# A change to a kernel

A Trainium2 kernel in Tile. Each change is traced through the code before it is run; then its result is given, and at the end why.

## The inputs

From the reference program:

~~~python
D_MODEL = 1024
BATCH = 1
SEQ = 1024
DEPTH = 1
CHUNK = 64
LEFT_CHUNKS = 8
BAND = LEFT_CHUNKS + 1
ATTN_HEADS = 8
HEAD_DIM = 64
D_ATTN = ATTN_HEADS * HEAD_DIM
MAX_REL = 256
REL_FUTURE = CHUNK - 1
N_REL = REL_FUTURE + MAX_REL + 1
D_SSM = D_MODEL // 2
SSM_GROUP = 16
SSM_GROUPS = D_SSM // SSM_GROUP
SSM_STATE = 64
STEP_MIN = 0.001
STEP_MAX = 0.1
N_BRANCH = 2
D_IN = 3 * D_ATTN + D_SSM + N_BRANCH * D_MODEL
N_GROUPS = 4
EXPERTS_PER_GROUP = 4
N_EXPERTS = N_GROUPS * EXPERTS_PER_GROUP
TOP_K = 2
D_EXPERT = D_MODEL // 4
EPS = 1e-6
NEG_INF = -1e30
kernel_name = 'hybrid_chunk_attn_s5_hmoe'
~~~

The reference program's inputs, by name, type and shape:

~~~text
x: float32 [1, 1024, 1024]
mix_norm_gain: float32 [1, 1024]
w_in: float32 [1, 1024, 4096]
b_gate: float32 [1, 2048]
q_gain: float32 [1, 64]
k_gain: float32 [1, 64]
rel_bias: float32 [1, 8, 320]
ssm_lambda_re: float32 [1, 32, 64]
ssm_lambda_im: float32 [1, 32, 64]
ssm_log_step: float32 [1, 32]
ssm_b_re: float32 [1, 32, 64, 16]
ssm_b_im: float32 [1, 32, 64, 16]
ssm_c_re: float32 [1, 32, 16, 64]
ssm_c_im: float32 [1, 32, 16, 64]
ssm_d: float32 [1, 512]
w_glu: float32 [1, 512, 512]
b_glu: float32 [1, 512]
w_branch: float32 [1, 1024, 1024]
w_out: float32 [1, 1024, 1024]
ffn_norm_gain: float32 [1, 1024]
w_group_router: float32 [1, 1024, 4]
group_bias: float32 [1, 4]
w_expert_router: float32 [1, 1024, 16]
expert_bias: float32 [1, 16]
w_e_gate: float32 [1, 16, 1024, 256]
w_e_up: float32 [1, 16, 1024, 256]
w_e_down: float32 [1, 16, 256, 1024]
~~~

## The kernel

This version passes the check below. Parts that the changes do not touch are left out, as marked.

~~~python
import math
from collections import deque
from contextlib import ExitStack
import concourse.bass as bass
import concourse.tile as tile
from concourse import mybir
from concourse._compat import with_exitstack
F32 = mybir.dt.float32
F32R = mybir.dt.float32r
BF = mybir.dt.bfloat16
I32 = mybir.dt.int32
U32 = mybir.dt.uint32
AF = mybir.ActivationFunctionType
OP = mybir.AluOpType
AX = mybir.AxisListType
T = 1024
D = 1024
KB = 8
EPS = 1e-6
# ... lines 20 to 25 stand in the diff
PRE = (0, 1, 2, 4)
FB, FQ = 4, 2
LIGHT, HEAVY, TAIL = (1, 1, 1), (0, 0, 1), (2, 2, 2)
SHARED = 5
SH = 2
@with_exitstack
def hybrid_layer(ctx, tc, a, out):
    nc = tc.nc
    act, dve, pe, pool, sp = nc.scalar, nc.vector, nc.tensor, nc.gpsimd, nc.sync
    const = ctx.enter_context(tc.tile_pool(name="const", bufs=1))
    main = ctx.enter_context(tc.tile_pool(name="main", bufs=NS))
    dram = ctx.enter_context(tc.tile_pool(name="dram", bufs=1, space=bass.MemoryType.DRAM))
    def s4(shape, dt, name):
        return main.tile(shape, dt, name=name, tag="s4")
    def f(ap):
        return ap.bitcast(F32)
    bg = deque()
    def pump(n=1):
        for _ in range(n):
            while bg:
                try:
                    next(bg[0])
                    break
                except StopIteration:
                    bg.popleft()
    ident = const.tile([128, 128], F32, name="ident")
    iot = const.tile([128, 128], F32, name="iot")
    pool.iota(iot, pattern=[[1, 128]], base=0, channel_multiplier=-1, allow_small_or_imprecise_dtypes=True)
    dve.tensor_scalar(ident, iot, 0.0, None, op0=OP.is_equal)
    nhalf = const.tile([128, 16], F32, name="nhalf")
    dve.memset(nhalf, -0.5)
    gmix = const.tile([128, KB], F32, name="gmix")
    hb = const.tile([128, 16], F32, name="hb")
    hg = const.tile([128, 4], F32, name="hg")
    qg = const.tile([128, 1], F32, name="qg")
    kg = const.tile([128, 1], F32, name="kg")
    small = const.tile([128, 16], F32, name="small")
    ss = const.tile([128, KB], F32, name="ss")
    rs = const.tile([128, KB], F32, name="rs")
    ph0, ph1 = ExitStack(), ExitStack()
    nrm = ph0.enter_context(tc.tile_pool(name="nrm", reuse_waits="tile", bufs=1))
    prm = ph1.enter_context(tc.tile_pool(name="prm", reuse_waits="tile", bufs=1))
    x1 = ph1.enter_context(tc.tile_pool(name="x1", reuse_waits="tile", bufs=NX1))
    ps = ph1.enter_context(tc.tile_pool(name="ps1", reuse_waits="tile", bufs=1, space=bass.MemoryType.PSUM))
    def pst(tag, bufs, n=512, p=128):
        t = ps.tile([128, 512], F32, name=tag, tag=tag, bufs=bufs)
        return t[:p, :n]
    def e4(shape, dt, name):
        return x1.tile(shape, dt, name=name, tag="e4")
    def unit_load(src, c0, name):
        lo = s4([128, KB, 128], F32, name + "r")
        sp.dma_start(lo, src[:, c0:c0 + 128].rearrange("(k p) c -> p k c", p=128))
        return lo
    def split(raw, name, new=None):
        hi = (new or s4)(list(raw.shape), F32R, name + "h")
        lo = (new or s4)(list(raw.shape), F32R, name + "l")
        act.activation(hi, raw, AF.Copy)
        dve.tensor_sub(lo, raw, f(hi))
        return hi, lo
    xt = [s4([128, D], F32, "xt") for _ in range(8)]
# ... lines 86 to 91 left out
    for m in range(1, 4):
        uw_raw.append(unit_load(a["w_in"], 1536 + 128 * m, "uw"))
    hh = [s4([128, T], F32R, "hh") for _ in range(KB)]
    hl = [s4([128, T], F32R, "hl") for _ in range(KB)]
    ub = [s4([128, 8, 128], F32, "ub") for _ in range(4)]
    uw = [None] * 4
    def norm_x(b):
        junk = e4([128, D], F32, "junk")
        act.activation(junk, xt[b], AF.Square, accum_out=ss[:, b:b + 1])
        dve.tensor_scalar(small[:, b:b + 1], ss[:, b:b + 1], 1.0 / D, EPS, op0=OP.mult, op1=OP.add)
        pool.tensor_tensor(rs[:, b:b + 1], small[:, b:b + 1], nhalf[:, :1], op=OP.pow)
        dve.tensor_scalar(xt[b], xt[b], rs[:, b:b + 1], None, op0=OP.mult)
    def x_transpose(p, b, kb):
        pe.transpose(p[:, b % 4 * 128:b % 4 * 128 + 128], xt[b][:, kb * 128:(kb + 1) * 128], ident)
    def h_out(p, half, kb):
        c = slice(512 * half, 512 * half + 512)
        act.activation(hh[kb][:, c], p, AF.Copy, scale=gmix[:, kb:kb + 1])
        dve.scalar_tensor_tensor(hl[kb][:, c], p, gmix[:, kb:kb + 1], f(hh[kb])[:, c],
                                 op0=OP.mult, op1=OP.subtract)
    def u_unit(half, m, step):
        wh, wl = uw[m]
        p = pst("mm", 4)
        for kb in range(KB):
            for n, (w, h) in enumerate(((wh, hh), (wh, hl), (wl, hh))):
                pe.matmul(p, w[:, kb], h[kb][:, 512 * half:512 * half + 512],
                          start=(kb == 0 and n == 0), stop=(kb == 7 and n == 2))
            step(kb)
        act.activation(ub[m][:, :, 64 * half:64 * half + 64], p.rearrange("p (c j) -> p j c", j=8), AF.Copy)
    with tc.manual_schedule():
        ph = [pst(t, n) for t, n in (("mm", 4), ("tr", 2), ("inc", 2)) for _ in range(n)]
# ... lines 122 to 126 left out
        for kb in range(KB):
# ... lines 128 to 163 left out
        step, lam = pt("step"), pt("lam")
# ... lines 165 to 262 left out
    def ssm_e(h):
        sl = slice(8 * h, 8 * h + 8)
# ... lines 265 to 289 left out
    def ssm_coef(q):
        sl = slice(4 * q, 4 * q + 4)
# ... lines 292 to 329 left out
    def ssm_taps(q):
        sl = slice(4 * q, 4 * q + 4)
# ... lines 332 to 349 left out
        sp.dma_start(Uq, bass.AP(tensor=ud[q].tensor, offset=ud[q].offset, ap=[[128, 128], [16384, 8], [1, 128]]))
# ... lines 351 to 353 left out
        sp.dma_start(Tt, bass.AP(tensor=gd[q].tensor, offset=gd[q].offset, ap=[[16, 128], [2048, 8], [1, 128]]))
# ... lines 355 to 366 left out
        act.activation(w, w, AF.Tanh, scale=0.7978845608028654)
# ... lines 368 to 374 left out
        for _ in ssm_e(0):
            pass
        for _ in ssm_coef(0):
# ... lines 378 to 479 left out
        for _ in gel:
# ... lines 481 to 485 left out
    def more():
        if pieces:
            s, k = pieces.popleft()
            t = s4([128, 2, 512], F32, "qr")
            rows = slice(256 * k, 256 * k + 256)
# ... lines 491 to 503 left out
    for _ in range(3):
        more()
    for half, m in ((1, 0), (1, 1), (1, 2), (0, 3), (1, 3)):
# ... lines 507 to 513 left out
    scale = deque()
# ... lines 515 to 519 left out
    def build_pair(p, half, tag="pt"):
# ... lines 521 to 544 left out
    for s in range(3):
# ... lines 546 to 548 left out
        for half in range(2):
# ... lines 550 to 577 left out
            st = nrm.tile([128, 2, 4, 8], F32, name="st", tag="st", bufs=2)
# ... lines 579 to 593 left out
    for _ in first:
# ... lines 595 to 600 left out
    wk = ph2.enter_context(tc.tile_pool(name="wk", reuse_waits="tile", bufs=1))
    ps = ph2.enter_context(tc.tile_pool(name="ps2", reuse_waits="tile", bufs=1, space=bass.MemoryType.PSUM))
# ... lines 603 to 612 left out
    def gates():
        for j, m in enumerate(PRE):
# ... lines 615 to 623 left out
            for half in range(2):
# ... lines 625 to 632 left out
                gt = wk.tile([128, 512], F32, name="gt", tag="gt", bufs=2)
# ... lines 634 to 638 left out
        for _ in range(n):
# ... lines 640 to 649 left out
    SM, PT, OV = {}, {}, {}
# ... lines 651 to 664 left out
    def do_softmax(n):
# ... lines 666 to 669 left out
        sm = wk.tile([128, 4], F32, name="sum", tag="sum", bufs=3)
# ... lines 671 to 682 left out
    def do_tr(n):
# ... lines 684 to 687 left out
        blocks = [(o, k) for o in range(2) for k in range(nk)]
        for c in range(0, 2 * nk, 4):
            part = blocks[c:c + 4]
# ... lines 691 to 695 left out
    def do_pv(n):
# ... lines 697 to 701 left out
        ov = OV[0]
# ... lines 703 to 753 left out
    for _ in gate:
# ... lines 755 to 760 left out
    tp = ph3.enter_context(tc.tile_pool(name="tp", reuse_waits="tile", bufs=1))
    xp = ph3.enter_context(tc.tile_pool(name="xp", reuse_waits="tile", bufs=8))
    ps = ph3.enter_context(tc.tile_pool(name="ps3", reuse_waits="tile", bufs=1, space=bass.MemoryType.PSUM))
    def h512(name):
        return tp.tile([128, 512], F32, name=name, tag=name, bufs=2)
    def x4(shape, dt, name):
        return xp.tile(shape, dt, name=name, tag="x4")
# ... lines 768 to 785 left out
        for kb in range(nk):
# ... lines 787 to 806 left out
        for kb in range(len(wor), len(wor) + n):
            wor.append(x4([128, D], F32, "wor"))
            sp.dma_start(wor[kb], a["w_out"][128 * kb:128 * kb + 128])
    def out_split(n):
        for kb in range(len(woh), len(woh) + n):
            woh.append(s4([128, D], F32R, "woh"))
            wol.append(s4([128, D], F32R, "wol"))
            act.activation(woh[kb], wor[kb], AF.Copy)
            (pool if kb % 2 else dve).tensor_tensor(wol[kb], wor[kb], f(woh[kb]), op=OP.subtract)
    for n, u in enumerate(units):
        if n + 2 < len(units):
            raw[n + 2] = u_load(units[n + 2])
        if n + 1 < len(units):
            spl[n + 1] = u_split(units[n + 1], raw.pop(n + 1))
        for j in range(2):
            v = units[min(n + j, len(units) - 1)]
            if v[0] == "b" and 8 * v[1] + v[2] in PRE and 8 * v[1] + v[2] not in tgs:
                t = x4([128, 2, 512], F32, "tg")
                sp.dma_start(t, gtd[PRE.index(8 * v[1] + v[2])].rearrange("p (x c) -> p x c", x=2))
                tgs[8 * v[1] + v[2]] = [t[:, 0], t[:, 1]]
        if n < 2:
            for q in (2 * n, 2 * n + 1):
                zh.append(s4([128, T], F32R, "zh"))
                zl.append(s4([128, T], F32R, "zl"))
                act.activation(zh[q], Z[q], AF.Copy)
# ... lines 832 to 836 left out
        w = spl.pop(n)
        if u[0] == "u":
            m = u[1]
            p = proj(w, zh, zl, 4)
            ysh.append(s4([128, T], F32R, "ysh"))
            ysl.append(s4([128, T], F32R, "ysl"))
            for half in range(2):
                c = slice(512 * half, 512 * half + 512)
                t = h512("t")
                act.activation(t, p[half], AF.Tanh, scale=0.25, bias=hg[:, m:m + 1])
                dve.scalar_tensor_tensor(t, t, 1.0, Z[m][:, c], op0=OP.add, op1=OP.mult)
                act.activation(ysh[m][:, c], t, AF.Copy, scale=0.25)
                dve.scalar_tensor_tensor(ysl[m][:, c], t, 0.25, f(ysh[m])[:, c], op0=OP.mult, op1=OP.subtract)
        elif u[0] == "g":
            p = proj(w, hh, hl, KB)
            t = x4([128, 2, 512], F32, "tg")
            for half in range(2):
                act.activation(t[:, half], p[half], AF.Tanh, scale=0.5, bias=hb[:, u[1]:u[1] + 1])
            tgs[u[1]] = [t[:, 0], t[:, 1]]
        else:
            m = u[2]
            tg = tgs.pop(8 * u[1] + m)
            if u[1] == 0:
                p = proj(w, yah, yal, 4)
                am[m] = s4([128, T], F32, "am")
                for half in range(2):
                    c = slice(512 * half, 512 * half + 512)
                    dve.scalar_tensor_tensor(am[m][:, c], tg[half], 1.0, p[half], op0=OP.add, op1=OP.mult)
            else:
                p = proj(w, ysh, ysl, 4)
                mh.append(s4([128, T], F32R, "mh"))
                ml.append(s4([128, T], F32R, "ml"))
                for half in range(2):
                    c = slice(512 * half, 512 * half + 512)
                    t = h512("t")
                    dve.scalar_tensor_tensor(t, tg[half], 1.0, p[half], op0=OP.add, op1=OP.mult)
                    (pool if m < 7 else dve).tensor_tensor(t, t, am[m][:, c], op=OP.add)
                    act.activation(mh[m][:, c], t, AF.Copy)
                    dve.tensor_sub(ml[m][:, c], t, f(mh[m])[:, c])
                am.pop(m)
    RAW = {}
    def load_expert(e):
        t1, t2 = [], []
        if isinstance(e, int):
            g, u, d = [a[n][e] for n in ("weg", "weu", "wed")]
        else:
            g, u, d = [a[n][bass.ds(e, 1)].rearrange("o r c -> (o r) c") for n in ("weg", "weu", "wed")]
        for k in range(4):
            t = s4([128, 2, 2, 256], F32, "w1r")
            for i, src in enumerate((g, u)):
                sp.dma_start(t[:, i], src.rearrange("(p k) c -> p k c", k=KB)[:, 2 * k:2 * k + 2])
            t1.append(t)
        for k in range(2):
            t = s4([128, D], F32, "w2r")
            sp.dma_start(t, d[128 * k:128 * k + 128])
            t2.append(t)
        return t1, t2
    out_split(2)
    ph3.close()
    ph4 = ExitStack()
    rt = ph4.enter_context(tc.tile_pool(name="rt", reuse_waits="tile", bufs=1))
    xp = ph4.enter_context(tc.tile_pool(name="xp4", reuse_waits="tile", bufs=7))
    ps = ph4.enter_context(tc.tile_pool(name="ps4", reuse_waits="tile", bufs=1, space=bass.MemoryType.PSUM))
    h2d = dram.tile([T, D], F32, name="h2d")
    def rtile(name, shape, dt=F32, bufs=1):
        return rt.tile(shape, dt, name=name, tag=name, bufs=bufs)
    def byk(t):
        return t.rearrange("p (k q) -> p q k", k=KB)
    def natural(t):
        return t.rearrange("p (q k) -> p q k", k=KB)
    grow = x4([128, D], F32, "grow")
    gnat = x4([128, D], F32, "gnat")
    sp.dma_start(gnat, bass.AP(tensor=a["gffn"].tensor, offset=a["gffn"].offset, ap=[[0, 128], [1, D]]))
    pool.tensor_copy(byk(grow), natural(gnat))
    def regroup(eng, dst, src):
        for d0, s0, n in ((0, 0, 12), (12, 20, 4), (16, 12, 8)):
            eng.tensor_copy(dst[..., d0:d0 + n], src[..., s0:s0 + n])
    rbias, rbias0 = rtile("rbias", [128, 24]), rtile("rbias0", [128, 24])
    sp.dma_start(rbias0, bass.AP(tensor=a["rbias"].tensor, offset=a["rbias"].offset, ap=[[0, 128], [1, 24]]))
    gT = rtile("gT", [128, KB])
    sp.dma_start(gT, a["gffnT"])
    regroup(pool, rbias, rbias0)
    wr, wr0 = rtile("wr", [128, KB, 24]), rtile("wr0", [128, KB, 24])
    sp.dma_start(wr0, a["w_router"])
    regroup(pool, wr, wr0)
    dve.tensor_mul(wr, wr, gT[:, :, None].to_broadcast([128, KB, 24]))
    wrs = rtile("wrs", [128, KB, 48], F32R)
    dve.tensor_copy(wrs[:, :, :24], wr)
    dve.tensor_sub(wrs[:, :, 24:], wr, f(wrs)[:, :, :24])
    i48 = rtile("i48", [128, 24])[:48]
    dve.tensor_add(i48, ident[:48, :24], ident[:48, 24:48])
    i144 = rtile("i144", [128, 144])
    pool.iota(i144, pattern=[[1, 144]], base=0, channel_multiplier=0, allow_small_or_imprecise_dtypes=True)
    thr = rtile("thr", [128, 16])
    dve.memset(thr[:, :8], 191.5)
    dve.memset(thr[:, 8:], 127.5)
    grp = rtile("grp", [128, 4])
    for c, g in enumerate((0, 3, 1, 2)):
        dve.memset(grp[:, c:c + 1], float(g))
    i8 = const.tile([128, 8], F32, name="i8")
    pool.tensor_copy(i8, i144[:, :8])
    num = const.tile([128, 16], F32, name="num")
# ... lines 939 to 944 stand in the diff
    pool.iota(eoff, pattern=[[1152, 16]], base=0, channel_multiplier=0, allow_small_or_imprecise_dtypes=True)
    dve.tensor_add(thr, thr, eoff)
    tok1 = rtile("tok1", [128, 8])
    pool.iota(tok1, pattern=[[128, 8]], base=1, channel_multiplier=1, allow_small_or_imprecise_dtypes=True)
    tri = rtile("tri", [128, 128], BF)
    dve.tensor_scalar(tri, iot, 0.0, None, op0=OP.is_gt)
    ones = rtile("ones", [128, 128], BF)
    dve.memset(ones, 1.0)
    cum = rtile("cum", [128, 16], BF)
    dve.tensor_scalar(cum, eoff, 1.0 / 128, None, op0=OP.mult)
    slot = ps.tile([128, 432], F32, name="slot", tag="slot", bufs=1)
    sq2, rs2 = rtile("sq2", [128, 16]), rtile("rs2", [128, 8])
    X1, X1T, LG, CH = {}, {}, {}, {}
    def x1_transpose(b, hf):
        if b >= 6 and hf == 0:
            X1T[b] = x4([128, KB, 128], F32, "x1T")
        if b < 6 and b % 2 == 0:
            X1T[b, hf] = [s4([128, 4, 256], F32R, n) for n in ("x1h", "x1l")]
        p = pst("tr", 2)
        for i in range(4):
            kb = 4 * hf + i
            pe.transpose(p[:, 128 * i:128 * i + 128], X1[b][:, 128 * kb:128 * kb + 128], ident)
        if b >= 6:
            act.activation(X1T[b][:, 4 * hf:4 * hf + 4].rearrange("p k c -> p (k c)"), p, AF.Copy)
            return
        hi, lo = [t[:, :, 128 * (b % 2):128 * (b % 2) + 128] for t in X1T[b - b % 2, hf]]
        p = p.rearrange("p (k c) -> p k c", k=4)
        act.activation(hi, p, AF.Copy)
        dve.tensor_sub(lo, p, f(hi))
    def logits(b, hf):
        if hf == 0:
            LG[b] = pst("lg", 2)
        for kb in range(4 * hf, 4 * hf + 4):
            pe.matmul(LG[b][:, :24], X1T[b][:, kb], wr[:, kb], start=(kb == 0), stop=(kb == 7))
    def pair_logits(b, hf):
        if hf == 0:
            LG[b, 0] = pst("lg", 2, n=256, p=48)
        g = LG[b, 0]
        hi, lo = X1T.pop((b, hf))
        for k in range(4):
            w = wrs[:, 4 * hf + k]
            pe.matmul(g, w, hi[:, k], start=(hf + k == 0), stop=False, skip_group_check=True)
            pe.matmul(g[:24], w[:, :24], lo[:, k], start=False, stop=(hf == 1 and k == 3), skip_group_check=True)
        if hf:
            t = LG[b, 1] = rtile("lgT", [128, 256])[:48]
            act.activation(t, LG.pop((b, 0)), AF.Copy)
    def pair_sum(b):
        t = LG.pop((b, 1))
        g = pst("lg", 2)
        for i in range(2):
            pe.matmul(g[:, 64 * i:64 * i + 24], t[:, 128 * i:128 * i + 128], i48, start=True, stop=True)
            LG[b + i] = g[:, 64 * i:64 * i + 64]
    def choose(b):
        X1T.pop(b, None)
        lg = rtile("lg", [128, 24], bufs=2)
        w = rtile("w", [128, 64], bufs=2)
        ix = rtile("ix", [128, 16], U32, bufs=2)
# ... lines 1002 to 1006 left out
        dve.scalar_tensor_tensor(lg, LG[b][:, :24], rs2[:, b:b + 1], rbias, op0=OP.mult, op1=OP.add)
# ... lines 1008 to 1019 left out
        last = act.activation(e2, dm, AF.Exp)
        OH = rtile("OH", [128, 2, 16], bufs=2)
        dve.tensor_tensor(OH, i144[:, None, :16].to_broadcast([128, 2, 16]),
                          ei[:, :, None].to_broadcast([128, 2, 16]), op=OP.is_equal)
        mk = rtile("mk", [128, 16], BF, bufs=2)
        dve.tensor_add(mk, OH[:, 0], OH[:, 1])
        dve.tensor_scalar(w1, e2, 1.0, gs, op0=OP.add, op1=OP.mult)
        dve.reciprocal(wk2[:, 0:1], w1)
        dve.tensor_mul(wk2[:, 1:2], wk2[:, 0:1], e2)
        wx = rtile("wx", [128, 2, 2], F32R, bufs=2)
        dve.tensor_scalar(wx[:, 0], wk2, 0.5, None, op0=OP.mult)
        dve.scalar_tensor_tensor(wx[:, 1], wk2, 0.5, f(wx)[:, 0], op0=OP.mult, op1=OP.subtract)
        CH[b] = (OH, mk, f(wx))
# ... lines 1033 to 1039 stand in the diff
        up, rk = rk[:, :16], rk[:, 16:]
# ... lines 1041 to 1046 stand in the diff
        dve.tensor_reduce(lin[:, 0:2], t2, AX.X, OP.add)
        dve.tensor_scalar(lin[:, 2:4], lin[:, 0:2], 1.0 / 128, -0.498, op0=OP.mult, op1=OP.add)
        dve.tensor_scalar(lin[:, 2:4], lin[:, 2:4], MAGIC, MAGIC, op0=OP.add, op1=OP.subtract)
        dve.scalar_tensor_tensor(lin[:, 4:6], lin[:, 2:4], -128.0, lin[:, 0:2], op0=OP.mult, op1=OP.add)
        LR = []
        for kx in range(2):
            L = rtile("L", [128, 128], F32R, bufs=4)
            R = rtile("R", [128, 3, 144], F32R, bufs=4)
            (pool if b < 6 else dve).tensor_scalar(L, i144[:, :128], lin[:, 4 + kx:5 + kx], None, op0=OP.is_equal)
            for j, v in enumerate((tok1[:, b:b + 1], wx[:, 0, kx:kx + 1], wx[:, 1, kx:kx + 1])):
                dve.tensor_scalar(R[:, j], i144, lin[:, 2 + kx:3 + kx], v, op0=OP.is_equal, op1=OP.mult)
            LR.append((L, R))
        CH[b] = LR
    def slots(b):
        for kx, (L, R) in enumerate(CH.pop(b)):
            pe.matmul(slot, L, R.rearrange("p a c -> p (a c)"), start=(b == 0 and kx == 0),
                      stop=(b == 7 and kx == 1), skip_group_check=True)
    def norm(b):
        dve.tensor_scalar(small[:, b:b + 1], sq2[:, 2 * b:2 * b + 1], sq2[:, 2 * b + 1:2 * b + 2], 1.0 / D,
                          op0=OP.add, op1=OP.mult)
        dve.tensor_scalar(small[:, b:b + 1], small[:, b:b + 1], EPS, None, op0=OP.add)
        pool.tensor_tensor(rs2[:, b:b + 1], small[:, b:b + 1], nhalf[:, :1], op=OP.pow)
    def h2_store(b):
# ... lines 1070 to 1077 stand in the diff
        tsl = slice(128 * b, 128 * b + 128)
        for half in range(2):
            c = slice(512 * half, 512 * half + 512)
            p = pst("mm", 3)
            for kb in range(KB):
                pe.matmul(p, mh[kb][:, tsl], woh[kb][:, c], start=(kb == 0), stop=False)
                pe.matmul(p, mh[kb][:, tsl], wol[kb][:, c], start=False, stop=False)
                pe.matmul(p, ml[kb][:, tsl], woh[kb][:, c], start=False, stop=(kb == 7))
                step = (half, kb)
                if step == (0, 3) and b:
                    x1_transpose(b - 1, 1)
                if step == (0, 6) and b:
# ... lines 1090 to 1092 left out
                    h2_store(b - 1)
                if step == (1, 4):
                    x1_transpose(b, 0)
                if b >= 2 and b % 2 == 0:
                    if step in ((0, 5), (0, 7)):
                        pair_logits(b - 2, kb // 6)
                    if step == (1, 1):
                        pair_sum(b - 2)
                        choose(b - 2)
                        choose(b - 1)
                    if step == (1, 6):
                        place(b - 2)
                if b >= 3 and b % 2:
                    if step == (0, 1):
                        slots(b - 3)
# ... lines 1108 to 1113 stand in the diff
                    logits(b, 0)
# ... lines 1115 to 1121 stand in the diff
            for t in xg:
# ... lines 1123 to 1174 stand in the diff
    dve.tensor_reduce(tab[:, :, :14], prod, AX.X, OP.add)
    for x in range(2):
        v = prod[:, x].rearrange("p (h q) e -> p h q e", h=2)[:, :, :SHARED - 1]
# ... lines 1178 to 1188 stand in the diff
            c = 7 * (p // 8) + p % 8 - 1
            NUM[p] = nc.values_load(whoi[0:1, c:c + 1], engines=[mybir.EngineType.SP], min_val=0, max_val=15,
                                    skip_runtime_bounds_check_because="a sum of one of the numbers 1 to 15")
        return NUM[p]
    WT = {}
    def split_expert(e):
        WT[e] = ([], [])
        for i, t in enumerate(RAW[e][0]):
            WT[e][0].append(split(t, "w1"))
            yield
# ... lines 1199 to 1229 stand in the diff
        both = len(tiles[n][0]) == 2
        hi = s4([128, KB, 128], F32 if both else F32R, "xT" if both else "xh")
        lo = None if both else sm.tile([128, KB, 128], F32R, name="xl", tag="xl", bufs=3)
        for hf in range(2):
            p = pst("tr", 2)
            for i in range(4):
                kb = 4 * hf + i
                pe.transpose(p[:, 128 * i:128 * i + 128], xg[n % 3][:, 128 * kb:128 * kb + 128], ident)
            c = hi[:, 4 * hf:4 * hf + 4].rearrange("p k c -> p (k c)")
            act.activation(c, p, AF.Copy)
            if lo is not None:
                dve.tensor_sub(lo[:, 4 * hf:4 * hf + 4].rearrange("p k c -> p (k c)"), p, f(c))
        XT[n] = (hi, lo)
    def gate_up(n, mid, step):
        es, _, gcol = tiles[n]
        hi, lo = XT.pop(n)
        p = pst("h", 2)
        pv = p.rearrange("p (g c) -> p g c", g=2)
        for kb in range(KB):
            if lo is None:
                for i, e in enumerate(es):
                    c = slice(64 * i, 64 * i + 64)
                    pe.matmul(pv[c], hi[:, kb, c], RAW[e][0][kb // 2][:, :, kb % 2], start=(kb == 0), stop=(kb == 7))
            else:
                wh, wl = [t[:, :, kb % 2] for t in WT[es[0]][0][kb // 2]]
                pe.matmul(pv, hi[:, kb], wh, start=(kb == 0), stop=False)
                pe.matmul(pv, hi[:, kb], wl, start=False, stop=False)
                pe.matmul(pv, lo[:, kb], wh, start=False, stop=(kb == 7))
            if kb == 3:
                mid()
            if kb % 2:
                step()
        t = sm.tile([128, 512], F32, name="sil", tag="sil", bufs=2)
        act.activation(t[:, :256], p[:, :256], AF.Tanh, scale=0.5)
        dve.scalar_tensor_tensor(t[:, :256], t[:, :256], 1.0, p[:, :256], op0=OP.add, op1=OP.mult)
        dve.scalar_tensor_tensor(t[:, 256:], t[:, :256], gcol, p[:, 256:], op0=OP.mult, op1=OP.mult)
        HID[n] = t
    def hid_t(n):
        both = len(tiles[n][0]) == 2
        t = HID.pop(n)
        p = pst("ht", 1, n=256)
        for i in range(2):
            pe.transpose(p[:, 128 * i:128 * i + 128], t[:, 256 + 128 * i:384 + 128 * i], ident)
        hi = sm.tile([128, 256], F32 if both else F32R, name="hif" if both else "hih",
                     tag="hif" if both else "hih", bufs=1 if both else 2)
        lo = None
        act.activation(hi, p, AF.Copy)
        if not both:
            lo = sm.tile([128, 256], F32R, name="hil", tag="hil", bufs=2)
            dve.tensor_sub(lo, p, f(hi))
        HID[n] = (hi, lo)
    def down(n, step):
        es = tiles[n][0]
        hi, lo = HID.pop(n)
        for half in range(2):
            c = slice(512 * half, 512 * half + 512)
            p = pst("y", 2)
            for k in range(2):
                ks = slice(128 * k, 128 * k + 128)
                if lo is None:
                    for i, e in enumerate(es):
                        pe.matmul(p[64 * i:64 * i + 64], hi[:, 128 * k + 64 * i:128 * k + 64 * i + 64],
                                  RAW[e][1][k][:, c], start=(k == 0), stop=(k == 1))
                else:
                    wh, wl = WT[es[0]][1][k]
                    pe.matmul(p, hi[:, ks], wh[:, c], start=(k == 0), stop=False)
                    pe.matmul(p, hi[:, ks], wl[:, c], start=False, stop=False)
                    pe.matmul(p, lo[:, ks], wh[:, c], start=False, stop=(k == 1))
            dve.tensor_add(og[n % 3][:, c], p, og[n % 3][:, c])
            step()
# ... lines 1300 to 1341 stand in the diff
    ph5.close()
# ... lines 1343 to 1348 stand in the diff
    dve.scalar_tensor_tensor(over, took, -64.0, cnt, op0=OP.mult, op1=OP.add)
    dve.tensor_scalar(over, over, 128.5, None, op0=OP.is_gt)
    dve.tensor_scalar(cols, cnt, 1.0 / 128, 127.5 / 128, op0=OP.mult, op1=OP.add)
    dve.tensor_scalar(cols, cols, MAGIC, MAGIC, op0=OP.add, op1=OP.subtract)
    dve.tensor_mul(cols, cols, over)
    most = ov.tile([128, 1], F32, name="most")
    dve.tensor_reduce(most, cols, AX.X, OP.max)
    cnti = ov.tile([128, 17], I32, name="cnti")
    dve.tensor_copy(cnti[:, :16], cols)
    dve.tensor_copy(cnti[:, 16:], most)
    idx, tel = ov.tile([128, 144], I32, name="idx"), ov.tile([128, 144], F32, name="tel")
    dve.tensor_scalar(tel, sl[:, :144], 0.0, 4096.0, op0=OP.is_equal, op1=OP.mult)
    telv = tel.rearrange("p (e c) -> p e c", c=9)[:, :, 1]
    dve.scalar_tensor_tensor(telv, took, 4096.0, telv, op0=OP.mult, op1=OP.add)
    dve.scalar_tensor_tensor(idx, sl[:, :144], -1.0, tel, op0=OP.add, op1=OP.add)
    idd = dram.tile([128, 144], I32, name="idd")
    ghd = dram.tile([128, 144], F32, name="ghd")
    sp.dma_start(idd, idx)
    sp.dma_start(ghd, sl[:, 144:288])
    most = nc.values_load(cnti[0:1, 16:17], min_val=0, max_val=9)
    with tc.If(most > 1):
        for e in range(16):
            mine = nc.values_load(cnti[0:1, e:e + 1], min_val=0, max_val=9)
            with tc.If(mine > 1):
                t1, t2 = load_expert((0, 1, 2, 3, 12, 13, 14, 15, 4, 5, 6, 7, 8, 9, 10, 11)[e])
                with tc.For_i(1, mine) as j:
                    xo = sm.tile([128, D], F32, name="xo")
                    yo = sm.tile([128, D], F32, name="yo")
                    io = sm.tile([128, 1], I32, name="io")
                    go = sm.tile([128, 1], F32, name="go")
                    sp.dma_start(io, idd[:, bass.ds(j + 9 * e, 1)])
                    sp.dma_start(go, ghd[:, bass.ds(j + 9 * e, 1)])
                    dve.memset(xo, 0.0)
                    dve.memset(yo, 0.0)
                    off = bass.IndirectOffsetOnAxis(ap=io[:, :1], axis=0)
                    pool.indirect_dma_start(out=xo, out_offset=None, in_=h2d, in_offset=off,
                                            bounds_check=T - 1, oob_is_err=False)
                    pool.indirect_dma_start(out=yo, out_offset=None, in_=out, in_offset=off,
                                            bounds_check=T - 1, oob_is_err=False)
                    xT = s4([128, KB, 128], F32, "xT")
                    for hf in range(2):
                        p = pst("tr", 2)
                        for i in range(4):
                            kb = 4 * hf + i
                            pe.transpose(p[:, 128 * i:128 * i + 128], xo[:, 128 * kb:128 * kb + 128], ident)
                        act.activation(xT[:, 4 * hf:4 * hf + 4].rearrange("p k c -> p (k c)"), p, AF.Copy)
                    p = pst("h", 1)
                    for kb in range(KB):
                        pe.matmul(p.rearrange("p (g c) -> p g c", g=2), xT[:, kb], t1[kb // 2][:, :, kb % 2], start=(kb == 0), stop=(kb == 7))
                    t = sm.tile([128, 512], F32, name="so")
                    act.activation(t[:, :256], p[:, :256], AF.Tanh, scale=0.5)
                    dve.scalar_tensor_tensor(t[:, :256], t[:, :256], 1.0, p[:, :256], op0=OP.add, op1=OP.mult)
                    dve.scalar_tensor_tensor(t[:, 256:], t[:, :256], go, p[:, 256:], op0=OP.mult, op1=OP.mult)
                    p = pst("tr", 2, n=256)
                    for i in range(2):
                        pe.transpose(p[:, 128 * i:128 * i + 128], t[:, 256 + 128 * i:384 + 128 * i], ident)
                    ht = sm.tile([128, 256], F32, name="ho")
                    act.activation(ht, p, AF.Copy)
                    for half in range(2):
                        c = slice(512 * half, 512 * half + 512)
                        p = pst("y", 2)
# ... lines 1410 to 1412 left out
                    pool.indirect_dma_start(out=out, out_offset=off, in_=yo, in_offset=None,
                                            bounds_check=T - 1, oob_is_err=False)
    ph6.close()
def _layout(i):
# ... lines 1417 to 1426 left out
    o = {
        "x": g("x"),
        "gmix": g("mix_norm_gain").reshape(8, 128).T,
        "w_in": g("w_in"),
        "bgate": g("b_gate").reshape(16, 128).T,
# ... lines 1432 to 1443 left out
        "bglu": swap(g("b_glu")[:, None]).reshape(4, 128).T,
        "w_glu": swap(swap(g("w_glu")).T).T,
# ... lines 1446 to 1472 left out
~~~

## The check

Each version is built for the chip and then run in the instruction-level simulator with its race detector on. The run must end, and the outputs must be finite and agree with the reference within bounds. A version can fail by a data race, a semaphore race, a deadlock, NaN or inf, wrong values, a read of memory that it has not written, or a refusal by the build. The simulator fills memory that was never written with NaN and refuses most reads of bytes that still belong to an earlier tile. Tile gives a tile its slot at its first write; tiles of one tag take their slots in the order in which the code first writes them, while other ready work may be reordered; a deadlock over slots is found when the kernel is built.

## Change 1, to the kernel above

~~~diff
--- before.py
+++ after.py
@@ -20,6 +20,7 @@
 BIG = 1e30
 NS = 40
 NX1 = 7
+EARLY = 6
 LB = 6
 XB = 6
 AH = 3
@@ -939,6 +940,8 @@
     pool.tensor_copy(num, i144[:, :16])
     pool.tensor_scalar(num[:, 4:8], num[:, 4:8], 8.0, None, op0=OP.add)
     pool.tensor_scalar(num[:, 8:], num[:, 8:], 4.0, None, op0=OP.subtract)
+    full = rtile("full", [128, 2])
+    dve.tensor_scalar(full, i144[:, 0:16:8], 1152.0, 128.0, op0=OP.mult, op1=OP.add)
     kofs = rtile("kofs", [128, 16])
     pool.tensor_scalar(kofs, i144[:, :16], -9217.0, None, op0=OP.mult)
     eoff = rtile("eoff", [128, 16])
@@ -1033,7 +1036,8 @@
         return last
     def place(b):
         OH, mk, wx = CH.pop(b)
-        r = LG.pop(b)[:, 32:48]
+        LG_ = LG.pop(b)
+        r = LG_[:, 32:48]
         pe.matmul(r, tri, mk, start=True, stop=False, skip_group_check=True)
         pe.matmul(r, ones, cum, start=False, stop=True, skip_group_check=True)
         rk = rtile("rk", [128, 32], bufs=2)
@@ -1041,6 +1045,12 @@
         dve.tensor_tensor(up, r, thr, op=OP.is_gt)
         dve.scalar_tensor_tensor(rk, up, 64.0, r, op0=OP.mult, op1=OP.add)
         dve.tensor_add(cum, cum, mk)
+        if b == EARLY - 1:
+            n2 = LG_[:, 48:50]
+            pe.matmul(n2, ones, cum[:, 0:16:8], start=True, stop=True, skip_group_check=True)
+            bump = rtile("bump", [128, 2])
+            dve.scalar_tensor_tensor(bump[:1], n2[:1], -1.0, full[:1], op0=OP.mult, op1=OP.add)
+            dve.scalar_tensor_tensor(cum[:1, 0:16:8], bump[:1], 0.0, cum[:1, 0:16:8], op0=OP.max, op1=OP.add)
         t2 = rtile("t2", [128, 2, 16], bufs=2)
         lin = rtile("lin", [128, 6], bufs=2)
         dve.tensor_mul(t2, OH, rk[:, None, :].to_broadcast([128, 2, 16]))
@@ -1070,8 +1080,79 @@
         h2 = x4([128, D], F32, "h2")
         act.activation(byk(h2), natural(X1[b]), AF.Copy, scale=rs2[:, b:b + 1])
         pool.tensor_tensor(h2, h2, grow, op=OP.mult)
-        sp.dma_start(h2d[128 * b:128 * b + 128], h2)
+        st = sp.dma_start(h2d[128 * b:128 * b + 128], h2)
         X1.pop(b)
+        if b >= EARLY:
+            for g in gathers:
+                tc.declare_no_dep(st.ins, g.ins, reason="rows of later blocks")
+    ide = const.tile([128, 2], I32, name="ide")
+    ghe = const.tile([128, 2], F32, name="ghe")
+    gathers = []
+    def early_tables():
+        te, tg = rtile("tee", [128, 2]), rtile("tge", [128, 2])
+        v = slot.rearrange("p (x e c) -> p x e c", x=3, c=9)[:, :, 0:16:8, 0]
+        dve.tensor_scalar(te, v[:, 0], 0.0, 4096.0, op0=OP.is_equal, op1=OP.mult)
+        dve.scalar_tensor_tensor(ide, v[:, 0], -1.0, te, op0=OP.add, op1=OP.add)
+        for i in range(2):
+            gathers.append(pool.indirect_dma_start(
+                out=xg[i], out_offset=None, in_=h2d,
+                in_offset=bass.IndirectOffsetOnAxis(ap=ide[:, i:i + 1], axis=0),
+                bounds_check=T - 1, oob_is_err=False))
+        dve.tensor_copy(tg, v[:, 1])
+        dve.tensor_add(ghe, tg, v[:, 2])
+    XE, HE_, OG = {}, {}, {}
+    acc = []
+    def access(ps_, ins):
+        for other, o in acc:
+            if other != ps_ and not any(x // 8 == y // 8 and x != y for x in other for y in ps_):
+                tc.declare_no_dep(ins.ins, o.ins, reason="other rows of the output")
+        acc.append((ps_, ins))
+    def early_xpose(i):
+        XE[i] = (s4 if i else x4)([128, KB, 128], F32, "xT")
+        for hf in range(2):
+            p = pst("tr", 2)
+            for j in range(4):
+                kb = 4 * hf + j
+                pe.transpose(p[:, 128 * j:128 * j + 128], xg[i][:, 128 * kb:128 * kb + 128], ident)
+            act.activation(XE[i][:, 4 * hf:4 * hf + 4].rearrange("p k c -> p (k c)"), p, AF.Copy)
+    def early_gate_up(i):
+        w = RAW[8 * i][0]
+        x = XE.pop(i)
+        p = pst("mm", 3)
+        for kb in range(KB):
+            pe.matmul(p.rearrange("p (g c) -> p g c", g=2), x[:, kb], w[kb // 2][:, :, kb % 2],
+                      start=(kb == 0), stop=(kb == 7))
+        t = rtile("sile", [128, 512], bufs=2)
+        act.activation(t[:, :256], p[:, :256], AF.Tanh, scale=0.5)
+        dve.scalar_tensor_tensor(t[:, :256], t[:, :256], 1.0, p[:, :256], op0=OP.add, op1=OP.mult)
+        dve.scalar_tensor_tensor(t[:, 256:], t[:, :256], ghe[:, i:i + 1], p[:, 256:], op0=OP.mult, op1=OP.mult)
+        HE_[i] = t
+    def early_hid_t(i):
+        t = HE_.pop(i)
+        p = pst("tr", 2, n=256)
+        for j in range(2):
+            pe.transpose(p[:, 128 * j:128 * j + 128], t[:, 256 + 128 * j:384 + 128 * j], ident)
+        HE_[i] = rtile("hife", [128, 256], bufs=2)
+        act.activation(HE_[i], p, AF.Copy)
+    def early_out(i):
+        OG[i] = s4([128, D], F32, "oge")
+        pool.memset(OG[i], 0.0)
+        g = pool.indirect_dma_start(out=OG[i], out_offset=None, in_=out,
+                                    in_offset=bass.IndirectOffsetOnAxis(ap=ide[:, i:i + 1], axis=0),
+                                    bounds_check=T - 1, oob_is_err=False)
+        tc.declare_no_dep(g.ins, xstore.ins, reason="rows of later blocks")
+        access((8 * i,), g)
+    def early_down(i):
+        h = HE_.pop(i)
+        for half in range(2):
+            c = slice(512 * half, 512 * half + 512)
+            p = pst("mm", 3)
+            for k in range(2):
+                pe.matmul(p, h[:, 128 * k:128 * k + 128], RAW[8 * i][1][k][:, c], start=(k == 0), stop=(k == 1))
+            dve.tensor_add(OG[i][:, c], p, OG[i][:, c])
+        access((8 * i,), pool.indirect_dma_start(
+            out=out, out_offset=bass.IndirectOffsetOnAxis(ap=ide[:, i:i + 1], axis=0),
+            in_=OG[i], in_offset=None, bounds_check=T - 1, oob_is_err=False))
     for b in range(8):
         xr = X1[b] = x4([128, D], F32, "xr")
         sp.dma_start(xr, a["x"][128 * b:128 * b + 128])
@@ -1108,6 +1189,10 @@
                         place(b - 2)
                     if step == (0, 5):
                         slots(b - 2)
+                        if b == 7:
+                            early_tables()
+                if b == 7 and step == (1, 6):
+                    early_xpose(0)
                 if step == (1, 5) and b == 7:
                     place(6)
                 if step == (1, 7) and b >= 6:
@@ -1115,7 +1200,7 @@
             dve.scalar_tensor_tensor(xr[:, c], p, 0.5, xr[:, c], op0=OP.mult, op1=OP.add)
             junk = pst("tr", 2)
             act.activation(junk, xr[:, c], AF.Square, accum_out=sq2[:, 2 * b + half:2 * b + half + 1])
-        sp.dma_start(out[128 * b:128 * b + 128], xr)
+        xstore = sp.dma_start(out[128 * b:128 * b + 128], xr)
         norm(b)
         if b == XB:
             xg = [s4([128, D], F32, "xg") for _ in range(2)]
@@ -1123,52 +1208,51 @@
                 pool.memset(t, 0.0)
         if b == LB:
             RAW[0] = load_expert(0)
+    RAW[8] = load_expert(4)
+    for i in range(2):
+        early_out(i)
     x1_transpose(7, 1)
     logits(7, 1)
+    early_gate_up(0)
     slots(6)
     last_act = choose(7)
+    early_xpose(1)
     place(7)
-    slots(7)
-    h2_store(7)
-    sl = const.tile([128, 432], F32, name="sl")
-    id0 = const.tile([128, 3], I32, name="id0")
-    gh0 = const.tile([128, 3], F32, name="gh0")
-    tx, te = rtile("tx", [128, 3]), rtile("te", [128, 3])
-    dve.tensor_scalar(te[:, :1], slot[:, :1], 0.0, 4096.0, op0=OP.is_equal, op1=OP.mult)
-    dve.scalar_tensor_tensor(id0[:, :1], slot[:, :1], -1.0, te[:, :1], op0=OP.add, op1=OP.add)
-    dve.tensor_copy(sl, slot)
-    dve.tensor_add(tx[:, 1:2], sl[:, 1:2], sl[:, 73:74])
-    dve.tensor_copy(tx[:, 2:3], sl[:, 72:73])
-    dve.tensor_scalar(te[:, 1:], tx[:, 1:], 0.0, 4096.0, op0=OP.is_equal, op1=OP.mult)
-    last_dve = dve.scalar_tensor_tensor(id0[:, 1:], tx[:, 1:], -1.0, te[:, 1:], op0=OP.add, op1=OP.add)
     cntp = pst("lg", 2)
     pe.matmul(cntp[:, :16], ones, cum, start=True, stop=True)
-    key = const.tile([128, 16], F32, name="key")
+    key = rtile("key", [128, 16])
     cnt = const.tile([128, 16], F32, name="cnt")
     dve.scalar_tensor_tensor(key, cntp[:, :16], 8.0, kofs, op0=OP.mult, op1=OP.add)
-    dve.tensor_sub(cnt, cntp[:, :16], eoff)
-    ph4.close()
-    ov = ctx.enter_context(tc.tile_pool(name="ovt", reuse_waits="tile", bufs=1))
-    rank = ov.tile([128, 2, 7], F32, name="rank")
-    ph5 = ExitStack()
-    sm = ph5.enter_context(tc.tile_pool(name="sm", reuse_waits="tile", bufs=1))
-    ps = ph5.enter_context(tc.tile_pool(name="ps5", reuse_waits="tile", bufs=1, space=bass.MemoryType.PSUM))
-    og = [sm.tile([128, D], F32, name=f"og{i}") for i in range(3)]
     key3 = key.rearrange("p (h e) -> p h e", h=2)[:, :, 1:]
     HE = [128, 2, 7, 7]
-    gt, OHP = sm.tile(HE, F32, name="gt"), sm.tile(HE, F32, name="OHP")
+    gt, OHP = rtile("gt", HE), rtile("OHP", HE)
+    rank = const.tile([128, 2, 7], F32, name="rank")
     dve.tensor_tensor(gt, key3[:, :, None, :].to_broadcast(HE), key3[:, :, :, None].to_broadcast(HE), op=OP.is_gt)
     dve.tensor_reduce(rank, gt, AX.X, OP.add)
     dve.tensor_tensor(OHP, rank[:, :, None, :].to_broadcast(HE), i8[:, None, :7, None].to_broadcast(HE), op=OP.is_equal)
     num3 = num.rearrange("p (h e) -> p h e", h=2)[:, :, 1:]
-    who, whoi = sm.tile([128, 14], F32, name="who"), sm.tile([128, 14], I32, name="whoi")
+    who, whoi = rtile("who", [128, 14]), const.tile([128, 14], I32, name="whoi")
     dve.tensor_mul(gt[:1], OHP[:1], num3[:1, :, None, :].to_broadcast([1, 2, 7, 7]))
     dve.tensor_reduce(who[:1], gt[:1].rearrange("p h q e -> p (h q) e"), AX.X, OP.add)
     dve.tensor_copy(whoi[:1], who[:1])
-    dve.tensor_add(sl[:, 144:288], sl[:, 144:288], sl[:, 288:])
+    dve.tensor_sub(cnt, cntp[:, :16], eoff)
+    slots(7)
+    h2_store(7)
+    early_hid_t(0)
+    early_gate_up(1)
+    early_down(0)
+    sl = const.tile([128, 288], F32, name="sl")
+    id0 = const.tile([128, 1], I32, name="id0")
+    gh0 = const.tile([128, 1], F32, name="gh0")
+    tx, te = rtile("tx", [128, 1]), rtile("te", [128, 1])
+    dve.tensor_copy(sl, slot[:, :288])
+    dve.tensor_add(tx, sl[:, 1:2], sl[:, 73:74])
+    dve.tensor_scalar(te, tx, 0.0, 4096.0, op0=OP.is_equal, op1=OP.mult)
+    last_dve = dve.scalar_tensor_tensor(id0, tx, -1.0, te, op0=OP.add, op1=OP.add)
+    dve.tensor_add(sl[:, 144:], sl[:, 144:], slot[:, 288:])
     slv = sl[:, :288].rearrange("p (x h e c) -> p x h e c", x=2, h=2, c=9)
-    prod, part = sm.tile([128, 2, 14, 7], F32, name="prod"), sm.tile([128, 2, 2, SHARED - 1], F32, name="part")
-    tab = sm.tile([128, 2, 13 + SHARED], F32, name="tab")
+    prod, part = rtile("prod", [128, 2, 14, 7]), rtile("part", [128, 2, 2, SHARED - 1])
+    tab = const.tile([128, 2, 13 + SHARED], F32, name="tab")
     for x in range(2):
         dve.tensor_mul(prod[:, x].rearrange("p (h q) e -> p h q e", h=2), OHP,
                        slv[:, x, :, None, 1:, 0].to_broadcast(HE))
@@ -1178,11 +1262,17 @@
         dve.tensor_mul(v, OHP[:, :, :SHARED - 1], slv[:, x, :, None, 1:, 1].to_broadcast([128, 2, SHARED - 1, 7]))
         dve.tensor_reduce(part[:, x], v, AX.X, OP.add)
     dve.tensor_add(tab[:, :, 14:], part[:, :, 0], part[:, :, 1])
-    idp, tep = sm.tile([128, 13 + SHARED], I32, name="idp"), sm.tile([128, 13 + SHARED], F32, name="tep")
+    idp, tep = const.tile([128, 13 + SHARED], I32, name="idp"), rtile("tep", [128, 13 + SHARED])
     dve.tensor_scalar(tep, tab[:, 0], 0.0, 4096.0, op0=OP.is_equal, op1=OP.mult)
     dve.scalar_tensor_tensor(idp, tab[:, 0], -1.0, tep, op0=OP.add, op1=OP.add)
-    dve.tensor_copy(gh0[:, 0::2], slv[:, 1, :, 0, 0])
-    dve.tensor_add(gh0[:, 1:2], sl[:, 145:146], sl[:, 217:218])
+    dve.tensor_add(gh0, sl[:, 145:146], sl[:, 217:218])
+    early_hid_t(1)
+    early_down(1)
+    ph4.close()
+    ph5 = ExitStack()
+    sm = ph5.enter_context(tc.tile_pool(name="sm", reuse_waits="tile", bufs=1))
+    ps = ph5.enter_context(tc.tile_pool(name="ps5", reuse_waits="tile", bufs=1, space=bass.MemoryType.PSUM))
+    og = [sm.tile([128, D], F32, name=f"og{i}") for i in range(3)]
     NUM = {0: 0, 8: 4}
     def number(p):
         if p not in NUM:
@@ -1199,31 +1289,24 @@
         for t in RAW[e][1]:
             WT[e][1].append(split(t, "w2"))
             yield
-    tiles = [((p,), id0[:, c:c + 1], gh0[:, c:c + 1]) if len(p_) == 1 else (p_, id0[:, c:c + 1], gh0[:, c:c + 1])
-             for c, p_ in enumerate(((0,), (0, 8), (8,))) for p in p_[:1]]
+    tiles = [None, None, ((0, 8), id0, gh0)]
     JS = [0, 5, 1, 6, 2, 7, 3, 4]
     for j in JS[1:]:
         for p_, c in (((j,), j - 1), ((j, 8 + j), 13 + j), ((8 + j,), 6 + j)):
             if len(p_) == 1 or j < SHARED:
                 tiles.append((p_, idp[:, c:c + 1], tab[:, 1, c:c + 1]))
     XT, HID = {}, {}
-    acc = []
     def gather(n):
         return pool.indirect_dma_start(out=xg[n % 3], out_offset=None, in_=h2d,
                                 in_offset=bass.IndirectOffsetOnAxis(ap=tiles[n][1], axis=0),
                                 bounds_check=T - 1, oob_is_err=False)
-    def access(n, ins):
-        for m, o in acc:
-            if m != n and not any(x // 8 == y // 8 and x != y for x in tiles[m][0] for y in tiles[n][0]):
-                tc.declare_no_dep(ins.ins, o.ins, reason="other rows of the output")
-        acc.append((n, ins))
     def gather_out(n):
-        access(n, pool.indirect_dma_start(
+        access(tiles[n][0], pool.indirect_dma_start(
             out=og[n % 3], out_offset=None, in_=out,
             in_offset=bass.IndirectOffsetOnAxis(ap=tiles[n][1], axis=0),
             bounds_check=T - 1, oob_is_err=False))
     def scatter(n):
-        access(n, pool.indirect_dma_start(
+        access(tiles[n][0], pool.indirect_dma_start(
             out=out, out_offset=bass.IndirectOffsetOnAxis(ap=tiles[n][1], axis=0),
             in_=og[n % 3], in_offset=None, bounds_check=T - 1, oob_is_err=False))
     def xpose(n):
@@ -1300,42 +1383,35 @@
         scatter(n)
     NT = len(tiles)
     seq = [p for j in JS for p in (j, 8 + j)]
-    for p in seq[:2]:
-        if p not in RAW:
-            RAW[p] = load_expert(number(p))
+    for p in seq[2:4]:
+        RAW[p] = load_expert(number(p))
     xg.append(s4([128, D], F32, "xg"))
-    gather(0)
-    last = gather(1)
+    pool.memset(xg[2], 0.0)
+    gather(2)
+    last = gather(3)
     with tc.issue_after(last.ins):
-        for t in xg[2:] + og:
+        for t in og:
             pool.memset(t, 0.0)
     with tc.issue_after(last_act.ins), tc.issue_after(last_dve.ins):
-        parts = split_expert(seq[0])
-        for _ in range(4):
-            next(parts)
-        xpose(0)
-        for _ in parts:
-            pass
-    for n in range(NT + 1):
+        xpose(2)
+    for n in range(2, NT + 1):
         if n < NT:
             es = tiles[n][0]
             i = seq.index(es[-1])
             alone = len(es) == 1
             if alone and i + 2 < 16:
                 RAW[seq[i + 2]] = load_expert(number(seq[i + 2]))
-            if not alone:
-                bg.append(split_expert(es[1]))
-            elif i + 1 < 16 and not (i % 2 == 0 and es[0] < SHARED):
-                bg.append(split_expert(seq[i + 1]))
+            if n + 1 < NT and len(tiles[n + 1][0]) == 1:
+                bg.append(split_expert(tiles[n + 1][0][0]))
             if n + 2 < NT:
                 gather(n + 2)
             gather_out(n)
             if n + 1 < NT:
                 xpose(n + 1)
-            gate_up(n, (lambda: hid_t(n - 1)) if n else (lambda: None), pump)
+            gate_up(n, (lambda: hid_t(n - 1)) if n > 2 else (lambda: None), pump)
         else:
             hid_t(n - 1)
-        if n:
+        if n > 2:
             down(n - 1, pump)
         while bg:
             pump()
@@ -1343,6 +1419,7 @@
     ph6 = ExitStack()
     sm = ph6.enter_context(tc.tile_pool(name="ov", reuse_waits="tile", bufs=1))
     ps = ph6.enter_context(tc.tile_pool(name="ps6", reuse_waits="tile", bufs=1, space=bass.MemoryType.PSUM))
+    ov = sm
     took, over, cols = [ov.tile([128, 16], F32, name=n) for n in ("took", "over", "cols")]
     dve.tensor_scalar(took.rearrange("p (h e) -> p h e", h=2)[:, :, 1:], rank, SHARED - 1.5, None, op0=OP.is_lt)
     dve.memset(took.rearrange("p (h e) -> p h e", h=2)[:, :, :1], 1.0)
~~~

### Trace

**Step 1. The diff, hunk by hunk.**
- `EARLY = 6`.
- `full`: new rt tile [128,2] from `i144[:, 0:16:8]`.
- `place`: keeps the whole `LG_`. At b=5 it adds a PSUM matmul into `LG_[:, 48:50]` and raises `cum[:1, 0:16:8]` by `bump`.
- `h2_store`: dependency waivers against `gathers`. New const tiles `ide`, `ghe`. New functions `early_*` with rt tags `tee`, `tge`, `sile` (bufs 2) and `hife` (bufs 2), one x4 tile, s4 tiles, and PSUM tags `mm` and `tr`.
- b loop: `early_tables()` at b=7 (0,5), `early_xpose(0)` at (1,6), `xstore` named.
- After the loop: expert 4 is loaded, two early tiles run, and `key`, `gt`, `OHP`, `who`, `prod`, `part`, `tep` move into rt. `rank`, `whoi`, `tab`, `idp` move to const. `sl` shrinks to 288 columns. Pool `ovt` goes.
- Tile list starts at n=2. `access` takes the pair. Preloads, memsets and splits change. `ov = sm` in ph6.

**Step 2. Does the bump keep later tokens out of the early tables?** `cum` starts at `eoff/128`, that is 9e, and the ones-matmul multiplies by 128, giving 1152e. `full` is [128, 9344], the end of column 0 for indices 0 and 8. `bump = full - n2` is 128 minus the count, and `op0=OP.max` with 0.0 clips it. Block 5 reads `r` before the bump, so only blocks 6 and 7 move. The largest value in row 0 of `cum` is about 72+6+128 = 206, exact in bf16 below 256. Indices and values agree.

**Step 3. Is `LG_[:, 48:50]` inside its tile?** `pair_sum` stores `g[:, 64 * i:64 * i + 64]`, so b=5 has 64 columns. The start flag clears the bank's bits, but the group in `r` has already stopped and data are kept. In bounds.

**Step 4. Are the waived orders true?** The gathers come at b=7 (0,5), after `slots(5)`. Their ids name tokens of blocks 0 to 5 only. `h2_store(6)` comes at (0,6) and writes rows 768 to 895, `h2_store(7)` rows 896 to 1023. Ids of empty slots are -1+4096 = 4095, dropped by `bounds_check=T - 1`. For the output, `xstore` is block 7's store, again disjoint. The stores of blocks 0 to 6 keep their dependency.

**Step 5. Who writes `xg`, `RAW[8]` and `NUM` first?** `xg` is created and memset at b=6, before the gathers. `RAW[8] = load_expert(4)` matches `num[8]` = 8-4 = 4. `xg[2]` and `og` have memsets before use. `ov` is assigned before `took`. Every new name has a writer.

**Step 6. Do s4 slots suffice (40)?** At the end of b=6: mh, ml, woh, wol 32, xg 2, RAW[0] 6, exactly 40. RAW[8] waits for the block-7 matmuls, which precede it and need none of it. At n=3: two w2 pairs 4, RAW[13] 6, WT[5] 12, RAW[1] 6, xg 3, xh 2 = 33. Splitting four w1 tiles adds 4 plus a transient 1: 38. Under 40.

**Step 7. Does the SBUF still hold everything while ph4 is open?** The diff puts two double-buffered tiles into `rt`, so the sum is formed per partition, tiles rounded to 32 B.

Large pools: main 40 × 4096 = 163840; xp4 7 × 4096 = 28672. Together 192512.

Const, before: ident 512, iot 512, nhalf 64, gmix 32, hb 64, hg 32, qg 32, kg 32, small 64, ss 32, rs 32, i8 32, num 64 = 1504. Then sl 1728, id0 32, gh0 32, key 64, cnt 64 = 1920. Total 3424.

rt, before, printed tiles: rbias pair 192, gT 32, wr and wr0 1536, wrs 1536, i48 96, i144 576, thr 64, grp 32, kofs 64, eoff 64, tok1 32, tri 256, ones 256, cum 32, sq2 64, rs2 32: 4864. lgT 1024, lg 192, w 512, ix 128, OH 256, mk 64, wx 64, rk 256, t2 256, lin 64: 2816. L 4 × 512 = 2048, R 4 × 1728 = 6912: 8960. tx and te 64. Total 16704.

Sum before: 192512 + 3424 + 16704 = 212640.

**Step 8. Against what limit?** The Trainium skill's SBUF page gives 224 KiB active and about 208 KiB usable once the 16 KiB descriptor scratch is taken out: 212992 bytes. The kernel issues indirect DMAs from `pool`, so that ring is in use. The earlier version fits with 352 bytes to spare, consistent with its passing and with pool counts cut to fit.

**Step 9. The same sum after the change.** Const: 1504 + ide 32, ghe 32, sl 1152, id0 32, gh0 32, cnt 64, rank 64, whoi 64, tab 160, idp 96 = 3232, down 192.

rt additions: full, bump, tee, tge 128; sile 2 × 2048 = 4096; hife 2 × 1024 = 2048; key 64; gt 416 and OHP 416; who 64; prod 800; part 64; tep 96. Sum 8192. New rt: 16704 + 8192 = 24896.

Sum after: 192512 + 3232 + 24896 = 220640, against 212992: 7648 bytes over. Does anything shrink to pay? `NS = 40` and `bufs=7` for xp4 are unchanged. The `ovt` and `sm` pools opened only after `ph4.close()`, so moving their tiles relieves nothing here. Left-out lines could only add tiles. Nothing printed closes the gap; even `sile` and `hife` alone (6144) exceed the old slack.

**Step 10. Remaining places.** x4 at b=7 (1,6): grow, xr7, h2 of block 6, x1T of block 7, XE[0], perhaps x1T of block 6, at most 6 of 7. Splits: each n that precedes a lone tile splits its expert, whose RAW is loaded (5 and 13 up front, then i+2). `sl[:, 144:]` and `slot[:, 288:]` are both 144 wide. No PSUM tag is added. These close.

**Step 11. Weighing.** The logic of the early tiles holds in the printed lines. The space overrun is met first, at build, on every schedule: ph4's pools need 220640 bytes of about 212992. The remaining doubt is whether the builder's real limit sits above 208 KiB. The forecast is a refusal for lack of SBUF space.

Verdict before the run: the build refuses it (chance of passing: 17 in 100).

### Result

The version was refused by the build.

~~~text
ValueError: Not enough space for pool "xp4" with 28 kb per partition, max_allocated=0 in MemoryType.SB. There was 20.375 kb per partition left
  Pool allocated at kernel.py:899
  line 1547, in kernel: hybrid_layer(tc, a, out)
~~~

## Why change 1 failed

Another version passed the same check. Against the failing version (the hunks that bear on the fault; 5 others are left out):

~~~diff
--- before.py
+++ after.py
@@ -912,12 +912,12 @@
     def regroup(eng, dst, src):
         for d0, s0, n in ((0, 0, 12), (12, 20, 4), (16, 12, 8)):
             eng.tensor_copy(dst[..., d0:d0 + n], src[..., s0:s0 + n])
-    rbias, rbias0 = rtile("rbias", [128, 24]), rtile("rbias0", [128, 24])
+    rbias, rbias0 = rtile("rbias", [128, 24]), x4([128, 24], F32, "rbias0")
     sp.dma_start(rbias0, bass.AP(tensor=a["rbias"].tensor, offset=a["rbias"].offset, ap=[[0, 128], [1, 24]]))
     gT = rtile("gT", [128, KB])
     sp.dma_start(gT, a["gffnT"])
     regroup(pool, rbias, rbias0)
-    wr, wr0 = rtile("wr", [128, KB, 24]), rtile("wr0", [128, KB, 24])
+    wr, wr0 = rtile("wr", [128, KB, 24]), x4([128, KB, 24], F32, "wr0")
     sp.dma_start(wr0, a["w_router"])
     regroup(pool, wr, wr0)
     dve.tensor_mul(wr, wr, gT[:, :, None].to_broadcast([128, KB, 24]))
@@ -1122,25 +1118,25 @@
         for kb in range(KB):
             pe.matmul(p.rearrange("p (g c) -> p g c", g=2), x[:, kb], w[kb // 2][:, :, kb % 2],
                       start=(kb == 0), stop=(kb == 7))
-        t = rtile("sile", [128, 512], bufs=2)
+        sh = s4([128, 768], F32, "sile")
+        t = sh[:, :512]
         act.activation(t[:, :256], p[:, :256], AF.Tanh, scale=0.5)
         dve.scalar_tensor_tensor(t[:, :256], t[:, :256], 1.0, p[:, :256], op0=OP.add, op1=OP.mult)
         dve.scalar_tensor_tensor(t[:, 256:], t[:, :256], ghe[:, i:i + 1], p[:, 256:], op0=OP.mult, op1=OP.mult)
-        HE_[i] = t
+        HE_[i] = t, sh[:, 512:]
     def early_hid_t(i):
-        t = HE_.pop(i)
+        t, h = HE_.pop(i)
         p = pst("tr", 2, n=256)
         for j in range(2):
             pe.transpose(p[:, 128 * j:128 * j + 128], t[:, 256 + 128 * j:384 + 128 * j], ident)
-        HE_[i] = rtile("hife", [128, 256], bufs=2)
-        act.activation(HE_[i], p, AF.Copy)
+        HE_[i] = h
+        act.activation(h, p, AF.Copy)
     def early_out(i):
         OG[i] = s4([128, D], F32, "oge")
         pool.memset(OG[i], 0.0)
-        g = pool.indirect_dma_start(out=OG[i], out_offset=None, in_=out,
+        g = pool.indirect_dma_start(out=OG[i], out_offset=None, in_=out[:128 * EARLY],
                                     in_offset=bass.IndirectOffsetOnAxis(ap=ide[:, i:i + 1], axis=0),
-                                    bounds_check=T - 1, oob_is_err=False)
-        tc.declare_no_dep(g.ins, xstore.ins, reason="rows of later blocks")
+                                    bounds_check=128 * EARLY - 1, oob_is_err=False)
         access((8 * i,), g)
     def early_down(i):
         h = HE_.pop(i)
@@ -1225,7 +1221,9 @@
     dve.scalar_tensor_tensor(key, cntp[:, :16], 8.0, kofs, op0=OP.mult, op1=OP.add)
     key3 = key.rearrange("p (h e) -> p h e", h=2)[:, :, 1:]
     HE = [128, 2, 7, 7]
-    gt, OHP = rtile("gt", HE), rtile("OHP", HE)
+    gt, OHP, prod = [t.rearrange("p (h q e) -> p h q e", h=2, q=7) if t.shape[1] == 98 else
+                     t.rearrange("p (x q e) -> p x q e", x=2, q=14) for t in
+                     (lambda t: (t[:, :98], t[:, 98:196], t[:, 256:452]))(s4([128, 452], F32, "rank"))]
     rank = const.tile([128, 2, 7], F32, name="rank")
     dve.tensor_tensor(gt, key3[:, :, None, :].to_broadcast(HE), key3[:, :, :, None].to_broadcast(HE), op=OP.is_gt)
     dve.tensor_reduce(rank, gt, AX.X, OP.add)
@@ -1251,7 +1249,7 @@
     last_dve = dve.scalar_tensor_tensor(id0, tx, -1.0, te, op0=OP.add, op1=OP.add)
     dve.tensor_add(sl[:, 144:], sl[:, 144:], slot[:, 288:])
     slv = sl[:, :288].rearrange("p (x h e c) -> p x h e c", x=2, h=2, c=9)
-    prod, part = rtile("prod", [128, 2, 14, 7]), rtile("part", [128, 2, 2, SHARED - 1])
+    part = rtile("part", [128, 2, 2, SHARED - 1])
     tab = const.tile([128, 2, 13 + SHARED], F32, name="tab")
     for x in range(2):
         dve.tensor_mul(prod[:, x].rearrange("p (h q) e -> p h q e", h=2), OHP,
~~~

While ph4 is open, `main`, `const`, `rt` and `xp4` must all fit in a partition. `xp4` needs 7 × 4096 = 28672 bytes (28 kb), and the message leaves 20.375 kb = 20864 bytes: 7808 short.

The change adds 8192 bytes to `rt`: `sile` 2 × 2048 and `hife` 2 × 1024 (6144), `prod` 800, `gt` and `OHP` 832, and small tiles 416. The smaller `sl` outweighs the additions to `const`, which shrinks by 192. Growth is thus 8000 bytes, and the earlier version had 8000 − 7808 = 192 bytes free. Nothing else shrank to pay: `NS = 40` and the seven x4 slots stayed, and the tiles formerly in `sm` and `ovt` had been opened only after `ph4.close()`.

The repair cures this by putting tiles in 4096-byte slots already paid for. `sile` and `hife` share one s4 tile of 3072 bytes (6144 saved). `gt`, `OHP` and `prod` become views of an s4 tile of 1808 bytes (1632 saved). `rbias0` and `wr0` move to x4 (864 saved). That is 8640 bytes, leaving 832 free.

The rule is the message's: a pool must fit in the space left. The Trainium skill's SBUF page gives about 208 KiB usable.

On a chip. The build refuses this version, so no program exists and nothing reaches a chip.

The trace in hindsight. The forecast was right. Step 9 decided it, with the right pools and the right growth. Step 8's "352 bytes to spare" is false: the message implies 192. Step 9's "7648 bytes over" is likewise 7808. Both miss the same 160 bytes. The result settles step 11's doubt about a higher limit.

A fault went unexamined: `gather_out(3)` for expert position 5 is issued before `scatter(2)` for `(0, 8)`. Positions 0 and 5 are in the same half, which `access` treats as possibly sharing rows, so an update could be lost (not run).

To carry over. When a change moves tiles from a later pool into one open beside larger pools, or adds double-buffered tags there, sum all the pools open at that point in bytes per partition, rounding included, against the usable space.
